# A change to a kernel

A Trainium2 kernel in Tile. Each change is traced through the code before it is run; then its result is given, and at the end why.

## The inputs

From the reference program:

~~~python
D_MODEL = 1024
BATCH = 1
SEQ = 1024
DEPTH = 1
DEC_BATCH = 8
DEC_SEQ = 1
PAST_LEN = 8192
PAGE_SIZE = 128
D_CONV = D_MODEL
CONV_A_WIDTH = 31
D_SSM = D_MODEL
SSM_HEAD_DIM = 64
SSM_HEADS = D_SSM // SSM_HEAD_DIM
SSM_GROUPS = 2
D_STATE = 128
SSM_CONV_WIDTH = 4
SSM_CHUNK = 128
D_XBC = D_SSM + 2 * SSM_GROUPS * D_STATE
D_MIX = D_CONV + D_SSM
D_IN = 2 * D_CONV + D_SSM + D_XBC + SSM_HEADS
D_FF = 2816
FFN_RES_WEIGHT = 0.5
NORM_EPS = 1e-5
kernel_name = "hybrid_conformerconv_ssd_macaron_step"
_first_inputs = setup_inputs
_narrow_inputs = setup_inputs
~~~

The reference program's inputs, by name, type and shape:

~~~text
x_prompt: float32 [1, 1024, 1024]
x_sample: float32 [8, 1, 1024]
state_conv_a: float32 [1, 8, 30, 1024]
state_conv_b: float32 [1, 8, 3, 1536]
state_ssm: float32 [1, 8, 16, 64, 128]
ffn1_norm: float32 [1, 1024]
ffn1_w_gate: float32 [1, 1024, 2816]
ffn1_w_up: float32 [1, 1024, 2816]
ffn1_w_down: float32 [1, 2816, 1024]
mix_norm: float32 [1, 1024]
w_in: float32 [1, 1024, 4624]
conv_dw_w: float32 [1, 31, 1024]
conv_dw_b: float32 [1, 1024]
conv_ln_g: float32 [1, 1024]
conv_ln_b: float32 [1, 1024]
ssm_conv_w: float32 [1, 4, 1536]
ssm_conv_b: float32 [1, 1536]
ssm_dt_bias: float32 [1, 16]
ssm_a_log: float32 [1, 16]
ssm_d: float32 [1, 16]
ssm_norm: float32 [1, 1024]
w_out: float32 [1, 2048, 1024]
ffn2_norm: float32 [1, 1024]
ffn2_w_gate: float32 [1, 1024, 2816]
ffn2_w_up: float32 [1, 1024, 2816]
ffn2_w_down: float32 [1, 2816, 1024]
final_norm: float32 [1024]
~~~

## The kernel

This version passes the check below. Parts that the changes do not touch are left out, as marked.

~~~python
import numpy as np
import concourse.bass as bass
import concourse.tile as tile
from concourse import mybir
F32 = mybir.dt.float32
F32R = mybir.dt.float32r
I32 = mybir.dt.int32
AF = mybir.ActivationFunctionType
ALU = mybir.AluOpType
P = 128
D_ = 1024
KT = 8
FF = 2816
NFT = FF // P
# ... lines 15 to 21 left out
NTOK = (NPR + NS, NPR)
BLOCKS = (((0, 260), (260, 260)), ((0, 512),))
GROUPS = (6, 5, 5, 6)
GROUPS7 = (3, 4, 4, 4, 3, 4)
GROUPS1A = (4, 3, 4, 4, 3, 4)
GROUPS1B = (6, 5, 5, 3, 3)
# ... lines 28 to 35 left out
    ("dw_w", 8 * WA), ("dw_b", 8), ("ln_g", 8), ("ln_b", 8),
    ("sc_w", 12 * WB), ("sc_b", 12), ("ssm_norm", 8), ("dskip", 8),
    ("dt_bias", 16), ("a_log", 16),
):
    _V[_n] = (_o, _w)
    _o += _w
NV = _o
class State:
    pass
class Unit:
# ... lines 46 to 52 stand in the diff
def size(x):
    n = 1
    for d in x.shape[1:]:
        n *= d
    return n
class Clock:
    def __init__(self):
        self.ready, self.used, self.late = {}, {}, []
        self.count, self.turn = 0, None
    def at(self, name, eng):
        if name not in self.ready:
            return 0.0
        t, e = self.ready[name]
        return t + (eng.own if e is eng else LATENCY)
    def reuse(self, new, old):
        self.used[named(new)] = max(self.used.get(named(old), 0.0), self.ready.get(named(old), (0.0,))[0])
    def defer(self, eng, reads, write, fn):
        self.late.append((eng, [named(r) for r in reads], named(write), fn, self.count))
        self.count += 1
# ... lines 72 to 75 left out
    def settle(self, reads, write):
        i = 0
        while i < len(self.late):
            _, r, w, _, at = self.late[i]
            if (w in reads or w == write or write in r) and (self.turn is None or at < self.turn):
                self.emit(self.late.pop(i))
                i = 0
            else:
                i += 1
    def note(self, eng, reads, write, cost):
        self.settle(reads, write)
        s = max(eng.t, self.used.get(write, 0.0), self.at(write, eng))
        for r in reads:
            s = max(s, self.at(r, eng))
        e = s + cost
        eng.t = eng.free(s, e)
        self.ready[write] = (e, eng)
        for r in reads:
            self.used[r] = max(self.used.get(r, 0.0), e)
    def can(self, eng, names, now, tol, but=None):
# ... lines 96 to 98 left out
        for q in self.late:
            if q is but:
# ... lines 101 to 103 left out
        return all(self.at(n, eng) <= lim for n in names)
# ... lines 105 to 114 left out
class Eng:
    def __init__(self, clk, eng, cost, own, ahead):
        self.clk, self.eng, self.cost, self.own, self.ahead, self.t = clk, eng, cost, own, ahead, 0.0
    def free(self, s, e):
        return e
    def __getattr__(self, op):
        f = getattr(self.eng, op)
        def call(*a, **k):
            aps = [x for x in (*a, *k.values()) if hasattr(x, "shape")]
            out = k["out"] if "out" in k else a[0]
            self.clk.note(self, [named(x) for x in aps if x is not out], named(out), self.cost(op, aps, k))
# ... lines 126 to 133 left out
class CostS:
    def __init__(self):
        self.table = None
    def __call__(self, op, aps, k):
        c = 0.095 + 0.00083 * size(k["out"]) + 0.0935 * sum(hasattr(k.get(q), "shape") for q in ("scale", "bias"))
# ... lines 139 to 153 left out
def body(tc, xt0, xt1, vec, tri, eye, hexp, wgu1, wgu2,
         win, wdt, wout, sca, scb, sst,
         wd1, wd2, yt0, yt1, ca_p, cb_p, st_p, ca_s, cb_s, st_s):
# ... lines 157 to 159 left out
    wp = tc.alloc_tile_pool(name="wp", bufs=3)
# ... lines 161 to 165 left out
    dr = tc.alloc_tile_pool(name="dr", bufs=1, space=bass.MemoryType.DRAM)
    clk = Clock()
    V = Eng(clk, nc.vector, cost_v, 0.12, AHEAD_V)
    S = Eng(clk, nc.scalar, CostS(), 0.05, AHEAD_S)
    T = Eng(clk, nc.tensor, cost_t, 0.0, 0.0)
    D = Queue(clk, nc.sync, cost_d, 0.0, 0.0)
    A = Queue(clk, nc.scalar, cost_d, 0.0, 0.0)
    B = Queue(clk, nc.gpsimd, cost_d, 0.0, 0.0)
    G = nc.gpsimd
    uid = [0]
    def store(out, in_):
        clk.defer(D, [in_], out, lambda: D.dma_start(out=out, in_=in_))
# ... lines 178 to 186 left out
    banks = [[0.0, None] for _ in range(4)]
    def aux():
        uid[0] += 1
        t = px.tile([P, 512], F32, tag="aux", name=f"aux{uid[0]}")
        min((q for q in banks if q[1] is None), key=lambda q: q[0])[1] = t
        return t
    def drop(t):
        q = next(q for q in banks if q[1] is t)
        q[0], q[1] = clk.used.get(named(t), 0.0), None
    def spare(n, now):
        return sum(q[1] is None and q[0] <= now for q in banks) >= n
    mms = []
    def bank():
        uid[0] += 1
        t = pm.tile([P, 512], F32, tag="mm", name=f"mm{uid[0]}")
        if len(mms) >= 4:
            clk.reuse(t, mms.pop(0))
        mms.append(t)
        return t
    def mmt(h, side=False):
        return [aux() if side else bank() for _ in BLOCKS[h]]
# ... lines 208 to 228 left out
    def constants():
# ... lines 230 to 234 left out
        S.activation(out=wdt_hl[:, :, 0], in_=w3, func=AF.Copy)
        yield need(V, wdt_hl)
        V.tensor_tensor(out=wdt_hl[:, :, 1], in0=w3, in1=wdt_hl[:, :, 0].bitcast(F32), op=ALU.subtract)
        yield need(S, vc)
        S.activation(out=aneg, in_=vv("a_log", 0, 16), func=AF.Exp)
        yield need(V, aneg)
        V.tensor_scalar(out=aneg, in0=aneg, scalar1=-1.0, scalar2=None, op0=ALU.mult)
    uctx = cons.tile([P, KT, WA - 1], F32, name="uctx")
    xctx = cons.tile([P, 12, WB - 1], F32, name="xctx")
    hst = [cons.tile([P, 512], F32, name=f"hst{g}") for g in range(2)]
# ... lines 245 to 250 stand in the diff
    def split(t, h, n=None):
        n = n or NTOK[h]
        hi = slot(n, F32R, "hi")
        lo = slot(n, F32R, "lo")
        S.activation(out=hi, in_=t[:, :n], func=AF.Copy)
        clk.defer(V, [t, hi], lo, lambda: V.tensor_tensor(out=lo, in0=t[:, :n], in1=hi.bitcast(F32), op=ALU.subtract))
        return hi, lo
    def split_scaled(t, h, scale):
        n = NTOK[h]
        hi = slot(n, F32R, "hi")
        lo = slot(n, F32R, "lo")
        S.activation(out=hi, in_=t[:, :n], func=AF.Copy, scale=scale)
        V.scalar_tensor_tensor(out=lo, in0=t[:, :n], scalar=scale, in1=hi.bitcast(F32), op0=ALU.mult, op1=ALU.subtract)
        return hi, lo
    def mm3(ps, w, acts, h, nk, m=P, blocks=None):
        hi, lo = w
        for k in range(nk):
            ah, al = acts[k]
            wh = hi[:, k * m:k * m + m]
            wl = lo[:, k * m:k * m + m]
# ... lines 271 to 275 left out
    def rsqrt_small(v, n):
# ... lines 277 to 279 left out
        V.tensor_scalar(out=t, in0=v.bitcast(I32), scalar1=1, scalar2=None, op0=ALU.logical_shift_right)
        V.tensor_scalar(out=y.bitcast(I32), in0=t, scalar1=-1, scalar2=0x5F3759DF, op0=ALU.mult, op1=ALU.add)
        for _ in range(3):
# ... lines 283 to 293 left out
        V.tensor_scalar(out=v, in0=ps[:, :nch], scalar1=1.0 / dim, scalar2=EPS, op0=ALU.mult, op1=ALU.add)
        drop(ps)
        return rsqrt_small(v, nch)
    def spread(y, n):
        pb = [aux()]
        for c in range(min(n, NPR) // P):
            tr(pb[0][:, c * P:(c + 1) * P], y[:, c:c + 1].to_broadcast([P, P]), ident)
        if n > NPR:
            pb.append(aux())
            fmm(pb[1][:, :NS], y[:, 4:5].to_broadcast([P, P]), ident[:, P - NS:])
        return pb
    def gather(pb, n, out, scale=1.0):
        for ps, c in zip(pb, (0, NPR)):
            w = min(n - c, NPR)
            S.activation(out=out[:, c:c + w], in_=ps[:, :w], func=AF.Copy, scale=scale)
            drop(ps)
    def rstd_task(acc, n, dim, out):
# ... lines 311 to 313 left out
        pb = spread(y, n)
        yield need(S, *pb)
        gather(pb, n, out)
    def add_sq(acc, t, first):
        if first:
# ... lines 319 to 321 left out
        S.activation(out=q, in_=t, func=AF.Square)
        clk.defer(V, [q], acc, lambda: V.tensor_tensor(out=acc, in0=acc, in1=q, op=ALU.add))
    def rms_task(st, h, gname, spill=None, keep=None):
        rs = slot(NTOK[h], nm="rs")
        yield from rstd_task(st.acc, NTOK[h], D_, rs)
        yield from norm_task(st, h, gname, rs, spill, keep)
    def norm_task(st, h, gname, rs, spill=None, keep=None, src=None):
        n = NTOK[h]
        if src:
            st.x = []
        hn = []
        last = None
        for k in range(KT + 1):
            while src and len(st.x) < min(k + 3, KT):
                st.x.append(slot(n, nm="x"))
                D.dma_start(out=st.x[-1], in_=src[len(st.x) - 1])
            if k < KT:
                yield need(V, st.x[k], rs)
                t = slot(n, nm="hn")
                V.scalar_tensor_tensor(out=t, in0=st.x[k][:, :n], scalar=vv(gname, k), in1=rs, op0=ALU.mult, op1=ALU.mult)
                if spill:
                    store(spill[k], st.x[k][:, :n])
                if keep:
                    store(keep[k], t)
                st.x[k] = None
            if last is not None:
                yield need(S, last)
                hn.append(split(last, h))
            last = t
        st.hn = hn
        if keep:
            st.hn7 = hn
    def sums(up, dn, h, tt):
# ... lines 355 to 358 left out
        V.tensor_tensor(out=a[:, :m], in0=up[:, m:], in1=up[:, :m], op=ALU.subtract)
        V.tensor_tensor(out=b[:, :m], in0=dn[:, m:], in1=up[:, m:], op=ALU.subtract)
        yield need(V, a)
        V.tensor_tensor(out=a[:, m:], in0=dn[:, m:], in1=a[:, :m], op=ALU.subtract)
        yield need(V, a)
        V.tensor_tensor(out=b[:, m:], in0=dn[:, :m], in1=a[:, m:], op=ALU.subtract)
# ... lines 365 to 369 left out
        tt.append(both)
    def pairs(h, src):
        got = []
        for k in range(KT // 2 + 2):
            if k < KT // 2:
                got.append([])
                for j in (k, k + KT // 2):
                    t = slot(NTOK[h], nm="x")
                    D.dma_start(out=t, in_=src[j])
                    got[-1].append(t)
                del t
            if k > 1:
                yield got.pop(0)
    def norm7(st, h, gname, rs, src=None, first=False):
        n = NTOK[h]
        hn7, st.read, tt = [None] * KT, [], []
        load = pairs(h, src) if src else None
        todo = []
        for k in range(KT // 2):
            xs = next(load) if src else (st.x[k], st.x[k + KT // 2])
            ts = []
            for i, j in enumerate((k, k + KT // 2)):
                yield need(V, xs[i], rs)
                t = slot(n, nm="hn")
                V.scalar_tensor_tensor(out=t, in0=xs[i][:, :n], scalar=vv(gname, j), in1=rs, op0=ALU.mult, op1=ALU.mult)
                st.read.append(j)
                yield need(S, t)
                hn7[j] = split(t, h, n if first or j > k else n // 2)
                ts.append(t)
            del xs
            if first:
                todo.append(ts)
            else:
                yield from sums(*ts, h, tt)
            del ts, t
        st.hn7 = hn7
        if first:
            st.hn = hn7
            while todo:
                yield from sums(*todo.pop(0), h, tt)
        st.tt = tt
    def sums7(st, h, src):
        tt = []
        load = pairs(h, src)
        for k in range(KT // 2):
            yield from sums(*next(load), h, tt)
        st.tt = tt
    def reload(st, h, src, d):
        if d == 0:
            st.x = []
        while len(st.x) < min(d + 2, KT):
            t = slot(NTOK[h], nm="x")
            D.dma_start(out=t, in_=src[len(st.x)])
# ... lines 423 to 440 stand in the diff
            if late_norm:
                for q, o, r in each(ps, h, t, st.rs):
                    V.tensor_tensor(out=o, in0=q, in1=r, op=ALU.mult)
                S.activation(out=t, in_=t, func=AF.Silu)
            else:
                for q, o in each(ps, h, t):
                    S.activation(out=o, in_=q, func=AF.Silu)
            return ps
        def up(f):
            def go(w):
                cur["u"] = mmt(h)
                mm3(cur["u"], w, st.hn, h, KT)
            def post():
                t = cur.pop(("t", f))
                for q, o in each(cur.pop("u"), h, t):
                    V.tensor_tensor(out=o, in0=o, in1=q, op=ALU.mult)
                if late_norm:
                    V.tensor_tensor(out=t, in0=t, in1=st.rs, op=ALU.mult)
                hs[f] = split(t, h)
                if f in (NFT - 1, (plain or 0) - 1):
# ... lines 461 to 467 stand in the diff
                if rows is not None and gi == 0:
                    reload(st, h, rows, d)
                side = cur["side"] = plain is not None and h == 0 and spare(2, T.t)
                cur["d"] = mmt(h, side)
                mm3(cur["d"], w, [hs[f0 + i] for i in range(nf)], h, nf)
            def post():
                for q, o in each(cur["d"], h, st.x[d]):
                    V.scalar_tensor_tensor(out=o, in0=q, scalar=0.5, in1=o, op0=ALU.mult, op1=ALU.add)
                if cur["side"]:
                    for q in cur["d"]:
                        drop(q)
                if gi == len(groups) - 1:
                    if d == 0:
                        st.acc = slot(n, nm="acc")
                    add_sq(st.acc, st.x[d], d == 0)
# ... lines 483 to 490 stand in the diff
            c, m = ((0, TAIL), (TAIL, n - TAIL))[b]
            def go(w):
                if b == 0:
                    kept[d] = w
                cur["d"] = [mmt(1)[0]]
                mm3(cur["d"], kept[d], [hs[f0 + i] for i in range(nf)], h, nf, blocks=((c, m),))
            def post():
                o = st.x[d][:, c:c + m]
                V.scalar_tensor_tensor(out=o, in0=cur["d"][0][:, :m], scalar=0.5, in1=o, op0=ALU.mult, op1=ALU.add)
                if d == 0:
                    st.acc = slot(m, nm="acc")
                add_sq(st.acc, o, d == 0)
                if d == KT - 1 and b == 0:
                    last(c, m)
            return Unit(None if b else wd[d][:, f0 * P:(f0 + nf) * P], nf * P, go, post, always, own=True)
        def seven(f):
            m = n // 2
            c = {}
            def prod(j, pb, new):
                def acts():
                    if j in (1, 2, 3):
                        o = m if j == 3 else 0
                        return [[t[:, o:o + m] for t in st.hn7[k + 4 * (j > 1)]] for k in range(4)]
                    o = m if j in (4, 6) else 0
                    return [[t[:, o:o + m] for t in both[j in (4, 7)]] for both in st.tt]
                def go(w):
                    if new:
                        c[pb] = bank()
                    hi, lo = w
                    for k, (ah, al) in enumerate(acts()):
                        wh, wl = hi[:, k * P:(k + 1) * P], lo[:, k * P:(k + 1) * P]
                        for i, (ww, aa) in enumerate(((wh, ah), (wh, al), (wl, ah))):
                            T.matmul(c[pb][:, :m], ww, aa, start=new and k + i == 0, stop=k == 3 and i == 2,
                                     skip_group_check=True)
                        run.step()
                return go
            def add(a, b, op=ALU.subtract):
                t = slot(512, nm="ws")
                clk.defer(V, [a, b], t, lambda: V.tensor_tensor(out=t, in0=a, in1=b, op=op))
                return t
            def fill(j):
                def go(raw):
                    if j == 1:
                        c["g"] = raw
                    if j == 5:
                        g, u = c["g"], raw
                        c["u"] = u
                        c[5] = add(u[:, :512], u[:, 512:], ALU.add)
                        c[6] = add(c[5], g[:, :512])
                        c[3] = add(g[:, 512:], c[6])
                        c[7] = add(g[:, :512], u[:, :512])
                        mine[4].free = [c[7]]
                    if j in (1, 2):
                        return c["g"][:, (j - 1) * 512:j * 512]
                    return c.pop("u")[:, 512:] if j == 4 else c.pop(j)
                return go
            def copy(pb, nm, o):
                if nm not in c:
                    c[nm] = slot(2 * m, nm=nm)
                S.activation(out=c[nm][:, o:o + m], in_=c[pb][:, :m], func=AF.Copy)
            def post(j):
                if j == 1:
                    copy("x", "pa", 0)
                elif j == 5:
                    copy("y", "pa", m)
                elif j == 2:
                    c["t"] = slot(n, nm="sg")
                    V.tensor_tensor(out=c["t"][:, :m], in0=c.pop("z")[:, :m], in1=c["pa"][:, :m], op=ALU.add)
                elif j == 6:
                    copy("x", "pb", 0)
                elif j == 3:
                    t = c["t"]
                    V.tensor_tensor(out=t[:, m:], in0=c.pop("y")[:, :m], in1=c["pb"][:, :m], op=ALU.add)
                    S.activation(out=t, in_=t, func=AF.Silu)
                elif j == 7:
                    V.tensor_tensor(out=c["pb"][:, m:], in0=c["x"][:, :m], in1=c.pop("pa")[:, m:], op=ALU.add)
                else:
                    t = c.pop("t")
                    V.tensor_tensor(out=t[:, :m], in0=t[:, :m], in1=c.pop("x")[:, :m], op=ALU.mult)
                    V.tensor_tensor(out=t[:, m:], in0=t[:, m:], in1=c.pop("pb")[:, m:], op=ALU.mult)
                    hs[f] = split(t, h)
                    c.clear()
                    if f == NFT - 1:
                        st.hn = st.hn7 = st.tt = None
# ... lines 575 to 581 stand in the diff
        def sevens():
            out, todo, held, old = [], [], [], None
            ends = {f0 + nf - 1: gi for gi, (f0, nf) in enumerate(zip(starts, groups))}
            def downs(k):
                for _ in range(min(k, len(todo))):
                    out.append(todo.pop(0))
            for f in range(plain, NFT):
                u = seven(f)
                out.append(u[1])
                if old:
                    out.append(old[7])
                out.extend((u[5], u[2]))
                if old:
                    out.append(old[4])
                    if f - 1 in ends:
                        gi = ends[f - 1]
                        (held if gi >= len(groups) - hold else todo).extend(down(gi, d) for d in range(KT))
                out.extend((u[6], u[3]))
                left = min(e for e in ends if e >= f) - f + 1
                downs(-(-len(todo) // left) - (4 if f == NFT - 1 else 0))
                old = u
            out.append(old[7])
            downs(len(todo) - 2)
            out.append(old[4])
            downs(2)
            return out, held
        out = []
        done = 0
        if plain is not None:
            for f in range(plain):
                out += [gate(f), up(f)]
                for gi in range(len(groups)):
                    if f == min(starts[gi] + groups[gi], plain - 1) and starts[gi] + groups[gi] <= plain:
                        out += [down(gi, d) for d in (NORMED if late_norm and gi == 0 else range(KT))]
            st.plain_end = len(out)
            more, held = sevens()
            out += more
            st.seven_end = len(out)
            out += held
            if last:
                return out + [end(d, b) for b in range(2) for d in range(KT)]
            return out + [down(len(groups) - 1, d) for d in range(KT)]
        for gi, (f0, nf) in enumerate(zip(starts, groups)):
            want = min(NFT, f0 + nf + 1)
# ... lines 626 to 628 left out
            if last and gi == len(groups) - 1:
                out += [end(d, b) for b in range(2) for d in range(KT)]
            else:
                out += [down(gi, d) for d in range(KT)]
        return out
    def win_units(h, st, mx):
        def ready():
            return st.hn is not None
        n = NTOK[h]
        cur = {}
        def mmul(m, post):
# ... lines 640 to 646 stand in the diff
                for q, o in each(cur.pop(KT + i), h, sg):
                    S.activation(out=o, in_=q, func=AF.Sigmoid)
            def post_a():
                sg = cur["sg"]
                u = slot(SLOT, nm="u")
                if h == 0:
                    G.memset(u[:, :WA - 1], 0.0)
                else:
                    S.activation(out=u[:, :WA - 1], in_=uctx[:, i, :], func=AF.Copy)
                for q, o, r in each(cur.pop(i), h, u[:, WA - 1:], sg):
                    V.tensor_tensor(out=o, in0=r, in1=q, op=ALU.mult)
                if h == 0:
                    S.activation(out=uctx[:, i, :], in_=u[:, NPR:NPR + WA - 1], func=AF.Copy)
                else:
                    store(ca_p[i], u[:, NPR:NPR + WA - 1])
                mx.u.append(u)
            return [mmul(KT + i, post_b), mmul(i, post_a)]
        def dtu():
            def go(w):
                ps = cur["dt"] = mmt(h)
                for k, (ah, al) in enumerate(st.hn):
# ... lines 668 to 673 left out
            def post():
                mx.dtT = slot(n, nm="dtT")
                for q, o in each(cur.pop("dt"), h, mx.dtT):
                    S.activation(out=o[:2 * HEADS], in_=q[:2 * HEADS], func=AF.Copy)
            return Unit(None, 0, go, post, ready)
        def xbc(i):
            def post():
                ps = cur.pop(24 + i)
                r = slot(SLOT, nm="xr")
                if h == 0:
                    G.memset(r[:, :WB - 1], 0.0)
                else:
                    S.activation(out=r[:, :WB - 1], in_=xctx[:, i, :], func=AF.Copy)
                for q, o in each(ps, h, r[:, WB - 1:]):
                    S.activation(out=o, in_=q, func=AF.Copy)
                if h == 0:
                    S.activation(out=xctx[:, i, :], in_=r[:, NPR:NPR + WB - 1], func=AF.Copy)
                    S.activation(out=sext[:, WB - 1, i, :], in_=r[:, NPR + WB - 1:NPR + WB - 1 + NS], func=AF.Copy)
                else:
                    store(cb_p[i], r[:, NPR:NPR + WB - 1])
                run.add([taps(i, r)], True)
            return mmul(24 + i, post)
        def taps(i, r):
# ... lines 697 to 717 left out
            if h == 0 and i == 11:
                store(cb_s, sext[:, 1:])
        def zu(i):
            def post():
                z = slot(n, nm="z")
                for q, o in each(cur.pop(16 + i), h, z):
                    S.activation(out=o, in_=q, func=AF.Silu)
                store(zsp[h][i], z)
                mx.z += 1
                if i == KT - 1:
                    st.hn = None
            return mmul(16 + i, post)
# ... lines 730 to 737 left out
    def wout_units(h, st, mx, out=None):
        n = NTOK[h]
        cur = {}
        def unit(d, j):
            def go(w):
# ... lines 743 to 746 left out
            def post():
                for q, o in each(cur["p"], h, st.x[d]):
                    V.tensor_tensor(out=o, in0=q, in1=o, op=ALU.add)
                if j:
                    if d == 0:
                        st.acc = slot(n, nm="acc")
                    add_sq(st.acc, st.x[d], d == 0)
                    if out is not None:
                        store(out[d], st.x[d])
                        st.x[d] = None
                if d == KT - 1:
                    if j:
                        mx.ysh = None
                    else:
                        mx.yah = None
            return Unit(wout[d][:, j, :], 1024, go, post, lambda: (mx.ya_ready, mx.ys_ready)[j])
        return [unit(d, j) for j in range(2) for d in range(KT)]
    def dt_steps(h, mx):
# ... lines 765 to 779 left out
        V.tensor_tensor(out=c3(x), in0=p4[:, :, 0], op=ALU.add,
                        in1=vv("dt_bias", 0, 16)[:, None, :].to_broadcast([P, nch, HEADS]))
        yield need(V, x)
        V.tensor_tensor(out=c3(x), in0=c3(x), in1=p4[:, :, 1], op=ALU.add)
# ... lines 784 to 786 left out
        V.scalar_tensor_tensor(out=e, in0=x, scalar=-1.0, in1=x, op0=ALU.mult, op1=ALU.max)
        yield need(S, e)
        S.activation(out=e, in_=e, func=AF.Exp, scale=-1.0)
        yield need(V, e)
        q = tl("dq")
        V.tensor_scalar(out=q, in0=e, scalar1=2.0, scalar2=None, op0=ALU.add)
# ... lines 793 to 795 left out
        V.tensor_tensor(out=e, in0=e, in1=q, op=ALU.mult)
        yield need(V, e)
        V.tensor_tensor(out=q, in0=e, in1=e, op=ALU.mult)
        yield need(V, q)
        p = tl("dp")
        V.tensor_scalar(out=p, in0=q, scalar1=1.0 / 17, scalar2=None, op0=ALU.mult)
# ... lines 802 to 804 left out
        V.tensor_scalar(out=x, in0=x, scalar1=0.0, scalar2=None, op0=ALU.max)
        V.scalar_tensor_tensor(out=p, in0=p, scalar=1.0, in1=e, op0=ALU.add, op1=ALU.mult)
        yield need(V, p)
        mx.dt = tl("dt")
        V.scalar_tensor_tensor(out=mx.dt, in0=p, scalar=2.0, in1=x, op0=ALU.mult, op1=ALU.add)
        yield need(V, mx.dt)
        mx.a = tl("da")
        V.tensor_tensor(out=c3(mx.a), in0=c3(mx.dt), op=ALU.mult,
                        in1=aneg[:, None, :].to_broadcast([P, nch, HEADS]))
# ... lines 814 to 821 left out
        S.activation(out=acsT[:W], in_=ps[:W, :P], func=AF.Copy)
        store(acsd[h].rearrange("c h t -> (c h) t"), acsT[:W])
        mx.cd = tiny(W, "cd", bufs=1)
        S.activation(out=mx.cd, in_=ps[:, P:P + W], func=AF.Copy)
# ... lines 826 to 831 left out
        S.activation(out=mx.acs, in_=ps[:, :W], func=AF.Copy)
# ... lines 833 to 835 left out
        V.tensor_tensor(out=mx.dte, in0=mx.cd, in1=mx.acs, op=ALU.subtract)
        yield need(S, mx.dte)
        S.activation(out=mx.dte, in_=mx.dte, func=AF.Exp)
        S.activation(out=mx.cd, in_=mx.cd, func=AF.Exp)
    def ssd_steps(h, mx):
        def loads(k):
# ... lines 842 to 850 left out
            if h or c:
                ee = rp.tile([P, 4, P], F32, tag="ee", name=f"ee{h}{k}")
                for j in range(2):
                    src = acsd[h][c, g * 8:g * 8 + 8].rearrange("(t j) i -> j t i", j=2)[j]
                    D.dma_start(out=ee[j * HD:(j + 1) * HD], in_=src[None].to_broadcast([HD, 4, P]))
            ahead.append((ab, ee))
        ahead = []
        def chunk(k):
            ab, ee = ahead.pop()
            c, g = divmod(k, 2)
            cs = slice(c * P, (c + 1) * P)
            hh = slice(c * HEADS + g * 8, c * HEADS + g * 8 + 8)
# ... lines 863 to 878 left out
            S.activation(out=btok, in_=ps[:, P:2 * P], func=AF.Copy)
# ... lines 880 to 894 left out
            if ee is not None:
# ... lines 896 to 918 left out
            src = yp
            if ee is not None:
# ... lines 921 to 930 left out
            else:
                yield need(V, yo, ee)
                src = slot(512, nm="t1")
# ... lines 934 to 955 left out
    def sample_steps(mx):
# ... lines 957 to 960 left out
        for j, src in enumerate((mx.dt, mx.a)):
# ... lines 962 to 973 left out
        pb = aux()
# ... lines 975 to 978 left out
        S.activation(out=bc[:NS], in_=pb[:NS], func=AF.Copy)
# ... lines 980 to 989 left out
        S.activation(out=da.rearrange("p (t b) -> p t b", t=KT), in_=ps3[:, :, 1], func=AF.Exp)
# ... lines 991 to 1014 left out
        for i, (g, bh, t) in enumerate(todo):
# ... lines 1016 to 1030 left out
            store(st_s[:, t, bh * 4:bh * 4 + 4], b3(s))
# ... lines 1032 to 1040 left out
    def conv_steps(h, mx):
        n = NTOK[h]
        mx.ya = []
        for i0 in range(0, KT, 2):
# ... lines 1045 to 1066 left out
            for i, ext in zip((i0, i0 + 1), exts):
                yield need(S, ext)
                S.activation(out=ext[:, WA - 1, :], in_=mx.u[i][:, NPR + WA - 1:NPR + WA - 1 + NS], func=AF.Copy)
                store(ca_s[i], ext[:, 1:])
# ... lines 1071 to 1096 left out
        mx.sum = acc
    def ln_steps(h, mx):
        n = NTOK[h]
        ya = mx.ya
        acc = mx.sum
        mx.sum = None
        yield need(T, acc, banks=1 + (h == 0))
        mu = slot(n, nm="mu")
        pb = [aux()]
        fmm(pb[0], ones, acc[:, :NPR])
        if h == 0:
            pb.append(aux())
            fmm(pb[1][:, :NS], ones, acc[:, NPR:n])
        del acc
        yield need(S, *pb)
        gather(pb, n, mu, 1.0 / D_)
        sq = slot(n, nm="acc")
        for i in range(KT + 1):
            if i < KT:
                yield need(V, mu)
                V.tensor_tensor(out=ya[i], in0=ya[i], in1=mu, op=ALU.subtract)
# ... lines 1118 to 1157 left out
    def mix_tasks(h, mx):
        def scan():
            yield lambda: mx.xn >= 12 and mx.dtT is not None
# ... lines 1161 to 1191 left out
    def final_task(st, acc, yt, c, n, direct=False):
# ... lines 1193 to 1195 left out
        pb = spread(y, n)
        rs = pb[0][:, :min(n, NPR)]
        if not direct:
            rs = slot(n, nm="rs")
            yield need(S, *pb)
            gather(pb, n, rs)
        for k in range(KT):
# ... lines 1203 to 1207 left out
            else:
                store(yt[k][:, c:c + n], o)
    class Runner:
        def __init__(self):
            self.tasks = []
            self.first = []
        def add(self, gens, urgent=False):
            (self.first if urgent else self.tasks).extend([None, g] for g in gens)
        def one(self, tol):
            for tasks in (self.first, self.tasks):
                for tk in tasks:
# ... lines 1219 to 1221 left out
                    if isinstance(q, tuple) and not (clk.can(q[0], q[1], T.t, tol) and spare(q[2], T.t)):
# ... lines 1223 to 1229 left out
        def step(self):
            clk.pump(T.t)
            while self.one(0.0) or self.one(TOL):
                clk.pump(T.t)
        def until(self, ready):
            tries = 0
            while not ready():
# ... lines 1237 to 1239 left out
                assert tries < 10000, (self.first, self.tasks)
    raws_used, parts_used = [], dict(hi=[], lo=[])
    def weights(i):
        u = units[i]
        raw = wp.tile([P, 1024], F32, tag="raw", name=f"wr{i}", bufs=RAWS)
        if len(raws_used) >= RAWS:
            old = raws_used.pop(0)
            clk.reuse(raw, old)
        raws_used.append(raw)
        D.dma_start(out=raw[:, :u.cols], in_=u.src)
        return raw
    def parts(i, raw):
        u = units[i]
        if u.fill:
            a = u.fill(raw)
# ... lines 1255 to 1267 stand in the diff
        cols = u.cols
        if u.own:
            hi, lo = slot(cols, F32R, "wh"), slot(cols, F32R, "wl")
        else:
            hi, lo = ring("hi", f"wh{i}"), ring("lo", f"wl{i}")
        S.activation(out=hi[:, :cols], in_=raw[:, :cols], func=AF.Copy)
        if u.summed:
# ... lines 1275 to 1296 stand in the diff
        m.dt_done = m.ssd_done = m.sample_done = m.gate_done = m.ya_ready = m.ys_ready = m.room = False
# ... lines 1298 to 1305 stand in the diff
    f2b = ffn_units(1, sb, wgu2, wd2, rows=xsp2[1], plain=PLAIN2B, groups=GROUPS7,
                    last=lambda c, m: run.add([final_task(sb, sb.acc, yt1, c, m)]))
    def stat(st, h):
        def go():
            st.rs = slot(NTOK[h], nm="rs")
            yield from rstd_task(st.acc, NTOK[h], D_, st.rs)
        return act(lambda: run.add([go()]))
    def room(h):
        mx[h].room = True
    def start_norm(st, h, g):
        return act(lambda: run.add([rms_task(st, h, g, spill=xsp[h])], True))
    def first_stat_b():
        def load(k):
            t = slot(NTOK[1], nm="x")
            D.dma_start(out=t, in_=xt1[k])
            return t
        def go():
# ... lines 1323 to 1328 left out
            sb.rs = slot(NTOK[1], nm="rs")
            yield from rstd_task(acc, NTOK[1], D_, sb.rs)
        run.add([go()])
    def first_norm_b():
        sb.x = []
        for k in range(KT):
            t = slot(NTOK[1], nm="x")
            D.dma_start(out=t, in_=xt1[k])
            sb.x.append(t)
        run.add([norm_task(sb, 1, "ffn1_norm", sb.rs, keep=nsp[1])], True)
    woa, wob = [wout_units(h, st, mx[h], xsp2[h]) for h, st in enumerate((sa, sb))]
    ua, ub = win_units(0, sa, mx[0]), win_units(1, sb, mx[1])
    prog = f1a[:STAT_B] + [act(first_stat_b)] + f1a[STAT_B:end_a] + [act(first_norm_b)] + f1a[end_a:]
    prog += [start_norm(sa, 0, "mix_norm")] + f1b[:LEAD]
    prog += [act(lambda: run.add(mix_tasks(0, mx[0])))] + ua + f1b[LEAD:plain_b]
    prog += [act(lambda: room(0))] + woa[:KT] + [act(lambda: run.add([sums7(sb, 1, nsp[1])], True))] + woa[KT:]
    prog += [stat(sa, 0)] + f1b[plain_b:seven_b]
    prog += [act(lambda: run.add([norm_task(sa, 0, "ffn2_norm", sa.rs, keep=nsp[0], src=xsp2[0])], True))]
    prog += f1b[seven_b:] + [start_norm(sb, 1, "mix_norm")] + f2a[:LEAD]
    prog += [act(lambda: run.add(mix_tasks(1, mx[1])))] + ub + f2a[LEAD:sa.plain_end]
    prog += [act(lambda: room(1))] + wob[:KT] + [act(lambda: run.add([sums7(sa, 0, nsp[0])], True))] + wob[KT:]
    prog += [stat(sb, 1)] + f2a[sa.plain_end:sa.seven_end]
# ... lines 1351 to 1357 stand in the diff
        sa.acc, sa.x, sa.hn = slot(n, nm="acc"), [slot(n, nm="x") for _ in range(KT)], []
        sa.rs = slot(n, nm="rs")
        sa.late = True
        raw = wp.tile([P, 1024], F32, tag="raw", name="wr0", bufs=RAWS)
        hi = wp.tile([P, 1024], F32R, tag="hi", name="wh0")
        lo = wp.tile([P, 1024], F32R, tag="lo", name="wl0")
        raws_used.append(raw)
        parts_used["hi"].append(hi)
        parts_used["lo"].append(lo)
        S.activation(out=dummy, in_=ones[:, :1], func=AF.Copy)
        for k in range(KT):
            D.dma_start(out=sa.x[k], in_=xt0[k])
            if k < 2:
                D.dma_start(out=raw[:, k * 512:(k + 1) * 512], in_=units[0].src[:, k * 512:(k + 1) * 512])
            if k == 4:
                raws = {1: weights(1)}
        raws[2] = weights(2)
        loaded = 2
        D.dma_start(out=ident, in_=eye)
        D.dma_start(out=vc[:, 32:], in_=vec[:, 32:])
        for k in range(KT):
            sa.hn.append(split_scaled(sa.x[k], 0, vv("ffn1_norm", k)))
            if k < 2:
                c = slice(k * 512, (k + 1) * 512)
                S.activation(out=hi[:, c], in_=raw[:, c], func=AF.Copy)
                V.tensor_tensor(out=lo[:, c], in0=raw[:, c], in1=hi[:, c].bitcast(F32), op=ALU.subtract)
            if k > 1:
                clk.settle([named(sa.acc)], None)
                add_sq(sa.acc, sa.x[k - 2], k == 2)
        ws = {0: (hi, lo), 1: parts(1, raws.pop(1))}
        for k in (KT - 2, KT - 1):
            add_sq(sa.acc, sa.x[k], False)
        clk.settle([named(ws[1][1])], None)
        clk.settle([named(sa.acc)], None)
        def first_norm():
            yield from rstd_task(sa.acc, n, D_, sa.rs)
            sa.late = False
            yield from constants()
            yield from norm7(sa, 0, "ffn1_norm", sa.rs)
        run.add([first_norm()], True)
        i, made = 0, 1
        for u in prog:
# ... lines 1400 to 1402 left out
            if ws[i] is not None:
                clk.settle([named(ws[i][1])], None)
            while True:
                j = loaded + 1
                while j < len(units) and units[j].src is None:
                    j += 1
                if j < len(units) and held[0] < (RAWS if units[j].fill else RAWS - 1):
                    raws[j], loaded = weights(j), j
                    held[0] += 1
                    continue
                j = made + 1
                if j < len(units) and j <= i + 6 and (j <= loaded or units[j].src is None) and (
                        sum(v.rings for v in units[i:j + 1]) <= 6):
                    ws[j], made = parts(j, raws.pop(j, None)), j
                    continue
                break
            run.until(u.ready)
            if i == 2:
                u.go(ws.pop(i), True)
                run.until(lambda: not sa.late)
                for v in units[:2]:
                    v.post()
                for q in u.post():
                    drop(q)
            else:
                u.go(ws.pop(i))
                if i > 2:
                    u.post()
            i += 1
        rest = final_task(sb, sb.acc, yt1, TAIL, NTOK[1] - TAIL, direct=True)
        for _ in range(3):
            next(rest)
        run.until(lambda: not run.tasks and not run.first)
        clk.settle([named(yt1)], None)
        for _ in rest:
            pass
        while clk.late:
            clk.emit(clk.late.pop(0))
    for p_ in (dr, px, pm, tp, rp, sp, wp, cons):
# ... lines 1442 to 1446 left out
PLAIN1B = 16
PLAIN2A = 10
PLAIN2B = 2
RAWS = 4
TAIL = 256
# ... lines 1452 to 1457 left out
def prep(inputs):
# ... lines 1459 to 1466 left out
    d["xt1"] = tT(xp[NPR:])
    def cols(v):
        return v.reshape(-1, P).T
    parts = [cols(g[n]) for n in ("ffn1_norm", "mix_norm", "ffn2_norm", "final_norm")]
    parts.append(g["conv_dw_w"].T.reshape(KT, P, WA).transpose(1, 0, 2).reshape(P, -1))
    parts += [cols(g[n]) for n in ("conv_dw_b", "conv_ln_g", "conv_ln_b")]
    parts.append(g["ssm_conv_w"].T.reshape(12, P, WB).transpose(1, 0, 2).reshape(P, -1))
    parts += [cols(g["ssm_conv_b"]), cols(g["ssm_norm"]), cols(np.repeat(g["ssm_d"], HD))]
# ... lines 1475 to 1482 left out
    for i in (1, 2):
        gt = ktile(g[f"ffn{i}_w_gate"])
        up = ktile(g[f"ffn{i}_w_up"])
        d[f"wgu{i}"] = np.ascontiguousarray(np.stack([gt, up], 2))
        d[f"wd{i}"] = ktile(g[f"ffn{i}_w_down"])
    d["win"] = ktile(g["w_in"][:, :36 * P])
# ... lines 1489 to 1500 left out
def post(r):
    y0 = r["yt0"].reshape(D_, -1).T
    y1 = r["yt1"].reshape(D_, -1).T
    c = np.ascontiguousarray
    return (
        c(np.concatenate([y0[:NPR], y1], 0)[None]),
        c(y0[NPR:][:, None, :]),
        c(r["ca_p"].reshape(D_, WA - 1).T[None, None]),
        c(r["cb_p"].reshape(-1, WB - 1).T[None, None]),
        c(r["st_p"].T.reshape(HEADS, HD, P)[None, None]),
        c(r["ca_s"].reshape(D_, WA - 1, NS).transpose(2, 1, 0)[None]),
        c(r["cb_s"].transpose(3, 1, 2, 0).reshape(NS, WB - 1, -1)[None]),
        c(r["st_s"].transpose(2, 1, 0, 3).reshape(NS, HEADS, HD, P)[None]),
    )
def kernel(**inputs):
# ... lines 1516 to 1527 left out
    return post({k: np.array(r.results[0][k]) for k in OUTS})
~~~

## The check

Each version is built for the chip and then run in the instruction-level simulator with its race detector on. The run must end, and the outputs must be finite and agree with the reference within bounds. A version can fail by a data race, a semaphore race, a deadlock, NaN or inf, wrong values, a read of memory that it has not written, or a refusal by the build. The simulator fills memory that was never written with NaN and refuses most reads of bytes that still belong to an earlier tile. Tile gives a tile its slot at its first write; tiles of one tag take their slots in the order in which the code first writes them, while other ready work may be reordered; a deadlock over slots is found when the kernel is built.

## Change 1, to the kernel above

~~~diff
--- before.py
+++ after.py
@@ -46,7 +46,7 @@
     def __init__(self, src, cols, go, post, ready, own=False, fill=None, free=None):
         self.src, self.cols, self.go, self.post, self.ready = src, cols, go, post, ready
         self.own, self.fill, self.free = own, fill, free
-        self.summed = False
+        self.summed, self.keep, self.low = False, None, []
         self.rings = 1 if fill else 2 * (src is not None and not own)
 def named(x):
     return (getattr(x, "tensor", None) or x).name
@@ -245,6 +245,9 @@
     xsp = [dr.tile([KT, P, NTOK[h]], F32, name=f"xsp{h}") for h in range(2)]
     nsp = [dr.tile([KT, P, NTOK[h]], F32, name=f"nsp{h}") for h in range(2)]
     xsp2 = [dr.tile([KT, P, NTOK[h]], F32, name=f"xsp2{h}") for h in range(2)]
+    lwin = dr.tile([36, P, 1024], F32, name="lwin")
+    lgu = dr.tile([NFT, P, 2, 1024], F32, name="lgu")
+    lwd = dr.tile([KT, P, FF], F32, name="lwd")
     zsp = [dr.tile([KT, P, NTOK[h]], F32, name=f"zsp{h}") for h in range(2)]
     acsd = [dr.tile([NCH, HEADS, P], F32, name=f"acsd{h}") for h in range(2)]
     bcd = dr.tile([4, NS, P], F32, name="bcd")
@@ -423,18 +426,25 @@
             st.x.append(t)
     def always():
         return True
-    def ffn_units(h, st, wgu, wd, late_norm=False, rows=None, last=None, plain=None, hold=1, groups=GROUPS):
+    def ffn_units(h, st, wgu, wd, late_norm=False, rows=None, last=None, plain=None, hold=1, groups=GROUPS, low=False):
         starts = [sum(groups[:g]) for g in range(len(groups))]
         def ready():
             return st.hn is not None
         n = NTOK[h]
         hs = {}
         cur = {}
+        def shared(u, f, j):
+            if low and h == 0:
+                u.keep = lgu[f][:, j]
+            elif low:
+                c = slice(512 * (j == 1 and f >= GROUPS1A[0]), 1024)
+                u.low = [(c, lgu[f][:, j, c])]
+            return u
         def gate(f):
             def go(w, side=False):
                 cur["g", f] = mmt(h, side)
                 mm3(cur["g", f], w, st.hn, h, KT)
-            return Unit(wgu[f][:, 0, :], 1024, go, lambda: post_gate(f), ready)
+            return shared(Unit(wgu[f][:, 0, :], 1024, go, lambda: post_gate(f), ready), f, 0)
         def post_gate(f):
             t = cur["t", f] = slot(n, nm="sg")
             ps = cur.pop(("g", f))
@@ -461,7 +471,7 @@
                     st.hn = None
                 if f == NFT - 1:
                     st.ffns += 1
-            return Unit(wgu[f][:, 1, :], 1024, go, post, ready)
+            return shared(Unit(wgu[f][:, 1, :], 1024, go, post, ready), f, 1)
         def down(gi, d):
             f0, nf = starts[gi], groups[gi]
             def go(w):
@@ -483,8 +493,13 @@
                 if d == KT - 1:
                     for i in range(nf):
                         hs.pop(f0 + i)
-            return Unit(wd[d][:, f0 * P:(f0 + nf) * P], nf * P, go, post,
-                        (lambda: d in st.read) if late_norm and gi == 0 else always)
+            u = Unit(wd[d][:, f0 * P:(f0 + nf) * P], nf * P, go, post,
+                     (lambda: d in st.read) if late_norm and gi == 0 else always)
+            if low and h == 0:
+                u.keep = lwd[d][:, f0 * P:(f0 + nf) * P]
+            elif low:
+                u.low = [(slice(0, nf * P), lwd[d][:, f0 * P:(f0 + nf) * P])]
+            return u
         kept = {}
         def end(d, b):
             f0, nf = starts[-1], groups[-1]
@@ -575,7 +590,14 @@
                         st.ffns += 1
             def unit(j, pb, new=False):
                 src = {1: wgu[f][:, 0, :], 5: wgu[f][:, 1, :]}.get(j)
-                return Unit(src, 1024, prod(j, pb, new), lambda: post(j), lambda: st.tt is not None, fill=fill(j))
+                v = Unit(src, 1024, prod(j, pb, new), lambda: post(j), lambda: st.tt is not None, fill=fill(j))
+                if low and j in (1, 2, 4):
+                    at = lgu[f][:, int(j == 4), 512 * (j > 1):512 * (j > 1) + 512]
+                    if h == 0:
+                        v.keep = at
+                    else:
+                        v.low = [(slice(0, 512), at)]
+                return v
             mine = {1: unit(1, "x", True), 5: unit(5, "y", True), 2: unit(2, "z", True), 6: unit(6, "x"),
                     3: unit(3, "y"), 7: unit(7, "x"), 4: unit(4, "x")}
             return mine
@@ -640,7 +662,12 @@
             def go(w):
                 cur[m] = mmt(h)
                 mm3(cur[m], w, st.hn, h, KT)
-            return Unit(win[m], 1024, go, post, ready)
+            u = Unit(win[m], 1024, go, post, ready)
+            if h == 0:
+                u.keep = lwin[m]
+            else:
+                u.low = [(slice(0, 1024), lwin[m])]
+            return u
         def glu(i):
             def post_b():
                 sg = cur["sg"] = slot(n, nm="sig")
@@ -1255,13 +1282,24 @@
             w = ring("hi" if halves[0] % 2 else "lo", f"ww{i}")
             halves[0] += 1
             hi, lo = w[:, :512], w[:, 512:]
-            clk.defer(S, [a], hi, lambda: S.activation(out=hi, in_=a, func=AF.Copy))
-            def rest():
-                V.tensor_tensor(out=lo, in0=a, in1=hi.bitcast(F32), op=ALU.subtract)
+            def through():
                 if u.free:
                     clk.settle([named(t) for t in u.free], None)
                     held[0] -= 2
+            def first():
+                S.activation(out=hi, in_=a, func=AF.Copy)
+                if u.low:
+                    through()
+            def rest():
+                V.tensor_tensor(out=lo, in0=a, in1=hi.bitcast(F32), op=ALU.subtract)
+                through()
+            clk.defer(S, [a], hi, first)
+            if u.low:
+                B.dma_start(out=lo.bitcast(F32), in_=u.low[0][1])
+                return hi, lo
             clk.defer(V, [a, hi], lo, rest)
+            if u.keep is not None:
+                store(u.keep, lo.bitcast(F32))
             return hi, lo
         if raw is None:
             return None
@@ -1275,22 +1313,32 @@
             S.activation(out=lo[:, :cols], in_=raw[:, :cols], func=AF.Copy, scale=-1.0)
             B.dma_start(out=lo[:, :cols].bitcast(F32), in_=raw[:, :cols], accum_op=ALU.add)
             held[0] -= 1
-            return hi, lo
+        for c, src in u.low:
+            B.dma_start(out=lo[:, c].bitcast(F32), in_=src)
+        made = sum(c.stop - c.start for c, _ in u.low)
+        if made == cols:
+            held[0] -= 1
         def last():
-            V.tensor_tensor(out=lo[:, :cols], in0=raw[:, :cols], in1=hi[:, :cols].bitcast(F32), op=ALU.subtract)
+            c = slice(0, cols - made)
+            V.tensor_tensor(out=lo[:, c], in0=raw[:, c], in1=hi[:, c].bitcast(F32), op=ALU.subtract)
             held[0] -= 1
-        clk.defer(V, [raw, hi], lo, last)
+        if not u.summed and made < cols:
+            clk.defer(V, [raw, hi], lo, last)
+        if u.keep is not None:
+            store(u.keep, lo[:, :cols].bitcast(F32))
         return hi, lo
     halves, held = [0], [2]
     def ring(tag, nm):
         t = wp.tile([P, 1024], F32R, tag=tag, name=nm)
         if len(parts_used[tag]) >= 3:
-            clk.reuse(t, parts_used[tag].pop(0))
+            old = parts_used[tag].pop(0)
+            clk.settle([], named(old))
+            clk.reuse(t, old)
         parts_used[tag].append(t)
         return t
     sa, sb = State(), State()
     sa.ffns = sb.ffns = 0
-    sa.tt = sb.tt = None
+    sa.tt = sb.tt = sb.hn = None
     mx = [State(), State()]
     for m in mx:
         m.u, m.xs, m.xn, m.z, m.dtT = [], [None] * 12, 0, 0, None
@@ -1298,8 +1346,8 @@
     run = Runner()
     def act(fn):
         return ("act", fn)
-    f1a = ffn_units(0, sa, wgu1, wd1, late_norm=True, plain=GROUPS1A[0], hold=2, groups=GROUPS1A)
-    f1b = ffn_units(1, sb, wgu1, wd1, rows=xt1, plain=PLAIN1B, hold=2, groups=GROUPS1B)
+    f1a = ffn_units(0, sa, wgu1, wd1, late_norm=True, plain=GROUPS1A[0], hold=2, groups=GROUPS1A, low=True)
+    f1b = ffn_units(1, sb, wgu1, wd1, rows=xt1, plain=PLAIN1B, hold=2, groups=GROUPS1B, low=True)
     plain_b, seven_b = sb.plain_end, sb.seven_end
     end_a = sa.seven_end
     f2a = ffn_units(0, sa, wgu2, wd2, rows=xsp2[0], plain=PLAIN2A, hold=2, groups=GROUPS2A)
@@ -1351,7 +1399,7 @@
     prog += [act(lambda: run.add([norm7(sb, 1, "ffn2_norm", sb.rs, xsp2[1], True)], True))] + f2a[sa.seven_end:]
     prog += f2b[:FINAL_A] + [act(lambda: run.add([final_task(sa, sa.acc, yt0, 0, NTOK[0])]))] + f2b[FINAL_A:]
     units = [u for u in prog if isinstance(u, Unit)]
-    for u in ua + ub:
+    for u in ua:
         u.summed = u.src is not None
     with tc.manual_schedule():
         n = NTOK[0]
~~~

### Trace

1. The diff, hunk by hunk.
 - `Unit`: adds `keep=None` and `low=[]`.
 - Three DRAM tiles in pool `dr`: `lwin` [36, P, 1024], `lgu` [22, P, 2, 1024], `lwd` [8, P, 2816], all F32.
 - `ffn_units`: new flag `low`. `shared` gives the gate and up units a `keep` (h == 0) or a `low` (h == 1) slice of `lgu`.
 - `down`: the same with `lwd`.
 - `seven`'s `unit`: the same for j in (1, 2, 4), on 512-wide slices of `lgu`.
 - `mmul`: the same with `lwin`.
 - `parts`, half units: `lo` comes either from V or from a B-queue load of `u.low`; a deferred `store(u.keep, ...)` on D is added.
 - `parts`, full units: low loads on B, a shortened subtract, a store of `keep`; `held` is decremented early when everything was loaded.
 - `ring`: `clk.settle([], named(old))` before the reuse of tags `hi` and `lo`.
 - `sa.hn` and `sb.hn` start as None; `f1a` and `f1b` get `low=True`; `summed` now covers only `ua`.

2. Slices of `lwd`. `GROUPS1A` = (4,3,4,4,3,4) has starts 0,4,7,11,15,18 and total 22. Group 0 is emitted in the plain part, groups 1 to 3 in `todo`. Group 4 ends at f = 17 and goes to `held`, and group 5 follows from `down(len(groups) - 1, d)`. Each stores `lwd[d][:, f0*P:(f0+nf)*P]`, up to column 2816. Does h = 1, with groups (6,5,5,3,3), read only stored columns? Its first read is columns 0:768, covered by groups 0 (0:512) and 1 (512:896); its last is 2432:2816, inside groups 5 (2304:2816). The order `NORMED` in group 0 stands in omitted lines, so its completeness is not visible. Apart from that, the slices cover the reads.

3. Slices of `lgu` for f >= 4. In h = 0, `seven(f)` stores j = 1 to `[f][:, 0, 0:512]`, j = 2 to `[f][:, 0, 512:1024]` and j = 4 to `[f][:, 1, 512:1024]`. The first half of up is never stored. Does h = 1 read it? `c = slice(512 * (j == 1 and f >= GROUPS1A[0]), 1024)` gives 512:1024 for up at f = 4..15, so `made` = 512 and `last` fills `lo[:, 0:512]` from `raw`. At f = 16..21 the h = 1 sevens load only j 1, 2 and 4. Those bytes exist. The values agree: `fill` returns `g[:, :512]`, `g[:, 512:]` and `u[:, 512:]`, and each kept `lo` is a minus its rounded `hi`.

4. `lwin`. For h = 0, `mmul` units are `summed`: `lo` becomes -hi by S, then the B queue accumulates `raw`, giving raw - hi. The `return` is gone, but `made` is 0, `if not u.summed and made < cols` skips the subtract, and `store(u.keep, lo[:, :cols].bitcast(F32))` follows. `held` drops once. A later store of bytes written by a DMA needs its completion semaphore, which the Trainium skill's DMA page requires between dependent DMAs; Tile generates that wait from the tracked write and read. `ub` follows `ua` in `prog`, so every m it reads was queued for storing earlier.

5. Can a load be traced before its deferred store? `B.dma_start(..., in_=src)` goes through `note`, whose `settle(reads, write)` emits every late entry with `w in reads`; names are per DRAM tile, so all pending `lgu` stores go first. These loads are not inside a deferred function, so `turn` does not restrict them. The order closes for every store that was queued.

6. Can a deferred store read a ring slot after its reuse? `ring` now runs `clk.settle([], named(old))`, which emits entries with `w == write` (the pending subtract) and `write in r` (the store). Both are traced before the new tile is written. With three tiles per tag and `sum(v.rings ...) <= 6`, the retiring tile's matmuls are already traced. An immediate B write may precede an older pending half's first write, but the slot it takes belongs to a retired tile, so no cycle arises.

7. `held` in low halves. `first` runs on S and calls `through`, which settles `c[7]` and frees two raws. Could `c[3]`, which also reads `g`, still be pending? It was deferred before `c[7]`, at `parts(u5)`, and unit 4 is prepared several units later, when unit 6 (needing `c[6]`) is due. `pump` is omitted, so this stays a possibility only, and an unlikely one. For a full unit with `made == cols`, `held[0] -= 1` comes after the immediate S read of `raw`; nothing else reads it.

8. Operands. The loads and stores move F32 to F32 through `bitcast(F32)`, so there is no cast; SBUF partition dim 0 has 128 rows. `B.dma_start` without `accum_op` is a plain SWDGE copy. `own` units occur only with `last`, which `f1a` and `f1b` lack.

9. Slices of `lgu` for f = 0..3. In h = 0 these should come from plain `gate(f)` and `up(f)`, whose `keep` is `lgu[f][:, 0]` and `lgu[f][:, 1]`. The only consumer of `u.keep` is `parts`. Is `parts` called for every unit? The prologue makes unit 0 by hand: `hi = wp.tile(... name="wh0")`, `lo = wp.tile(... name="wl0")`, then for k < 2 `S.activation(out=hi[:, c], ...)` and `V.tensor_tensor(out=lo[:, c], ...)`. Next comes `ws = {0: (hi, lo), 1: parts(1, raws.pop(1))}`. The main loop starts with `i, made = 0, 1` and calls `parts(j, ...)` for `j = made + 1`, so from 2.

10. Which unit is 0? `prog` begins with `f1a[:STAT_B]` and `f1a` begins `out += [gate(f), up(f)]` at f = 0, so `units[0]` is `gate(0)` of h = 0, with `keep = lgu[0][:, 0]`. No prologue line stores `lo` there, and the diff adds none. The omitted lines are unchanged code from before `keep` and `lgu` existed, so they cannot store it either. `up(0)` is unit 1 and is stored through `parts(1)`, into `lgu[0][:, 1]` only. No other unit has `lgu[0][:, 0]` as its `keep`.

11. Who reads it? `f1b` has `plain=PLAIN1B` = 16, so `gate(0)` of h = 1 exists with `low = [(slice(0, 1024), lgu[0][:, 0, 0:1024])]`. In `parts`, `B.dma_start(out=lo[:, c].bitcast(F32), in_=src)` copies 128 x 1024 words that nothing wrote; `made == cols`, so no subtract replaces them. `mm3` would use that `lo` as stationary weights for all eight k, carrying NaN into `cur["g", 0]` and from there through h = 1.

12. Weighing. The ring settle, the name-based ordering and the slice cover hold; the `c[3]` timing is only possible and unlikely. The unwritten `lgu[0][:, 0]` is certain on every schedule: `keep` of the hand-made unit 0 is never honoured. The expected first failure is the read of never-written DRAM by the first gate load of `f1b`; NaN in the results would be its consequence.

Verdict before the run: it reads memory that it has not written, or goes out of bounds (chance of passing: 3 in 100).

### Result

The version produced NaN or inf.

~~~text
NonfiniteError: lgu_100 has 131072 nan elements, 100%
~~~

## Trying a fix

Steps 9 to 11 found it: 131072 is 128 x 1024, the slice `lgu[0][:, 0]` that the gate(0) load of `f1b` reads, and 100% of it is NaN. The hand-made unit 0 must store its own `lo` there, as `parts` does for every other kept unit.

~~~diff
--- before.py
+++ after.py
@@ -1433,4 +1433,5 @@
                 clk.settle([named(sa.acc)], None)
                 add_sq(sa.acc, sa.x[k - 2], k == 2)
+        store(units[0].keep, lo[:, :1024].bitcast(F32))
         ws = {0: (hi, lo), 1: parts(1, raws.pop(1))}
         for k in (KT - 2, KT - 1):
~~~

Both halves of `wl0` are traced before the deferred store, and the settle in `ring` emits that store before the slot is reused. The later load settles every pending `lgu` store by name. The last unstored slice that is read is thus closed. The remaining risk is a fault in the order of slots or the early release of `held`; the counts checked against `rings` leave it small. Chance of passing: 82 in 100.

The patched version passed the check.

The run confirms the cause for the simulator; the patched version was not run on a chip. The patch cures the fault: the store supplies the missing slice and adds the order of that write before its read. It gives up no part of the change. The forecast's "the counts checked against `rings` leave it small" is loose at the last f of h = 1, where the `rings` of all units in `prog` from its unit 2 through its unit 4 sum to six, so that unit 4 can be prepared while `c[3]` is pending.

## Why change 1 failed

The rule comes from the code: each slice that a later pass loads needs a writer traced before the load, and `keep` is honoured only inside `parts`. Before the change `last` computed this `lo` from `raw` in the second pass too, which protected it. By the code, a chip would be harmed as well: it would take whatever bytes lie there as the low part of the weights (not run).

The trace in hindsight. The forecast was right about the failure and its cause; the check filed it as NaN found in `lgu` itself rather than as an unwritten read. Steps 9 to 11 decided it.

One detail of step 7 is false: unit 4 is not prepared when unit 6 is due. By `sum(v.rings for v in units[i:j + 1]) <= 6` the earliest point in h = 1 is when unit 3 is due, whose settle has already emitted `c[3]`, except at the last f, where it is when unit 2 is due and `c[3]` may still be pending.

Step 2 left the completeness of `NORMED` open and step 7 the timing of `c[3]`, because the lines are left out. The failing run does not settle the completeness of `NORMED`; the patched version keeps its lines and passes the check, which closes it for the simulator's run only. Step 1 misreads one hunk: the diff sets only `sb.hn` to None, while `sa.hn` is set to `[]` in the prologue as before. The failure does not depend on it.

To carry over. When a change makes one pass save a derived buffer through a shared helper for a later pass to load, list every producer of that buffer, and check that each one whose slice the later pass loads, those built by hand in a prologue included, saves it before that load.
